# A change to a kernel

A Trainium2 kernel in Tile. Each change is traced through the code before it is run; then its result is given, and at the end why.

## The inputs

From the reference program:

~~~python
D_MODEL = 1024
BATCH = 1
SEQ = 1024
DEPTH = 1
GRID_W = 64
CTX_LEN = 256
MIX_WIDTH = D_MODEL
POOL_WIDTH = MIX_WIDTH // 2
N_POOL_GROUPS = 4
POOL_GROUP_DIM = POOL_WIDTH // N_POOL_GROUPS
POOL_WINDOWS = (2, 4, 8, 16)
ATTN_WIDTH = MIX_WIDTH - POOL_WIDTH
N_HEADS = 8
HEAD_DIM = ATTN_WIDTH // N_HEADS
NA_KH = 8
NA_KW = 16
NA_QB = 16
NA_KB = 32
NA_NCB = GRID_W // NA_QB
D_FF = 4 * D_MODEL
N_MOD = 6
EPS = 1e-6
kernel_name = 'hybrid_pool_natten_dit_block'
_drawn_inputs = setup_inputs
def setup_inputs(seed: int = 0) -> dict:
    key = jax.random.key(seed)
    ks = jax.random.split(key, 17)
    D = D_MODEL
    nrm = jax.random.normal
    return {
        'x': nrm(ks[0], (BATCH, SEQ, D), jnp.float32),
        'c': nrm(ks[1], (BATCH, D), jnp.float32),
        'ctx': nrm(ks[2], (BATCH, CTX_LEN, D), jnp.float32),
        'c_ctx': nrm(ks[3], (D,), jnp.float32),
        'w_mod': nrm(ks[4], (DEPTH, D, N_MOD * D), jnp.float32) * (0.5 * D ** -0.5),
        'b_mod': nrm(ks[5], (DEPTH, N_MOD * D), jnp.float32) * 0.02,
        'g_pre_mix': 1.0 + 0.1 * nrm(ks[6], (DEPTH, D), jnp.float32),
        'g_post_mix': 1.0 + 0.1 * nrm(ks[7], (DEPTH, D), jnp.float32),
        'g_pre_mlp': 1.0 + 0.1 * nrm(ks[8], (DEPTH, D), jnp.float32),
        'g_post_mlp': 1.0 + 0.1 * nrm(ks[9], (DEPTH, D), jnp.float32),
        'w_in': nrm(ks[10], (DEPTH, D, POOL_WIDTH + 3 * ATTN_WIDTH), jnp.float32) * D ** -0.5,
        'pool_w': nrm(ks[11], (DEPTH, N_POOL_GROUPS, POOL_GROUP_DIM, POOL_GROUP_DIM), jnp.float32) * POOL_GROUP_DIM ** -0.5,
        'pool_scale': 1.0 + 0.1 * nrm(ks[12], (DEPTH, POOL_WIDTH), jnp.float32),
        'rpb': 0.1 * nrm(ks[13], (DEPTH, N_HEADS, 2 * NA_KH - 1, 2 * NA_KW - 1), jnp.float32),
        'w_out': nrm(ks[14], (DEPTH, MIX_WIDTH, D), jnp.float32) * MIX_WIDTH ** -0.5,
        'w_mlp_in': nrm(ks[15], (DEPTH, D, D_FF), jnp.float32) * D ** -0.5,
        'w_mlp_out': nrm(ks[16], (DEPTH, D_FF, D), jnp.float32) * D_FF ** -0.5,
    }
def setup_inputs(seed=0):
    import zlib
    import numpy as np
    out = dict(_drawn_inputs(seed))
    spreads = {}
    factors = {'rpb': 8.0}
    for name, (base, spread) in spreads.items():
        noise = np.random.default_rng([zlib.crc32(name.encode()), seed]).standard_normal(out[name].shape)
        drawn = base * np.exp(spread * noise) if base else spread * noise
        out[name] = __import__('jax').numpy.asarray(drawn.astype(out[name].dtype))
    for name, factor in factors.items():
        out[name] = (out[name] * factor).astype(out[name].dtype)
    return out
~~~

## The kernel

This version passes the check below. Parts that the changes do not touch are left out, as marked.

~~~python
from contextlib import ExitStack, contextmanager
from itertools import chain, islice
import numpy as np
import concourse.bass as bass
import concourse.tile as tile
from concourse import mybir
from concourse.masks import make_identity
from concourse._compat import with_exitstack
F32 = mybir.dt.float32
F32R = mybir.dt.float32r
AF = mybir.ActivationFunctionType
ALU = mybir.AluOpType
# ... lines 13 to 22 left out
HD = 64
# ... lines 24 to 29 left out
QR, QC = 16, 8
NM = GW // QC
NLOC = 3 * P
NKEY = NLOC + CTX
# ... lines 34 to 50 left out
        lo, hi = w // 2, w - 1 - w // 2
# ... lines 52 to 64 left out
def hybrid_block(ctx, tc, x, ctx_in, w_mod, b_mod, gp1, gp2, w_in, pool_w, rpb, w_out, w1, w2, vectors,
                 mask, edge, out):
    nc = tc.nc
    sub, mul, add = ALU.subtract, ALU.mult, ALU.add
    const = ctx.enter_context(tc.tile_pool(name="const", bufs=1))
    wraw = ctx.enter_context(tc.tile_pool(name="wraw", bufs=4))
    whl = ctx.enter_context(tc.tile_pool(name="whl", bufs=8))
# ... lines 72 to 76 left out
    def sm(name, n, bufs=1):
        return small.tile([P, n], F32, tag=name.split("_")[0], name=name, bufs=bufs)
# ... lines 79 to 81 left out
    def in_order(*engines):
# ... lines 83 to 85 left out
        yield last
        assert nc.cur_bb is block
        for i in block.bb.instructions[n:]:
            if i.engine in engines:
                if i.engine in last:
                    tc.add_manual_dep(i, last[i.engine].name,
                                      mybir.DependencyInfo(mybir.DependencyClass.NoSync, mybir.DependencyReason.DATA),
                                      reason="order")
                last[i.engine] = i
    tiles = lambda a: a.rearrange("(r m c) d -> m r c d", r=QR, m=NM)
# ... lines 96 to 103 left out
        nc.scalar.activation(junk, src, AF.Square, scale=D ** -0.5, accum_out=ms)
    def rsqrt_of(name, ms, more=None):
        v = sm(f"v{name}", 1, 4)
        if more is None:
# ... lines 108 to 110 left out
        r = sm(f"r{name}", 1, 4)
        nc.gpsimd.tensor_tensor(r, v, nhalf, ALU.pow)
        return r
    def high_part(src, hi, factor=1.0):
        if factor == 1.0:
            nc.scalar.copy(hi, src)
        else:
            nc.scalar.activation(hi, src, AF.Copy, scale=factor)
    def low_part(src, hi, lo, factor=1.0):
        if factor == 1.0:
            nc.vector.tensor_tensor(lo, src, hi.bitcast(F32), sub)
        else:
            nc.vector.scalar_tensor_tensor(lo, src, factor, hi.bitcast(F32), mul, sub)
    def split(src, hi, lo, factor=1.0):
        high_part(src, hi, factor)
        low_part(src, hi, lo, factor)
# ... lines 127 to 131 left out
    def step_split(src, hi, lo, factor=1.0):
# ... lines 133 to 142 left out
    def high_low(name, raw, factor=1.0):
        hi = whl.tile([P, 1024], F32R, tag="hl", name=f"{name}h")
        lo = whl.tile([P, 1024], F32R, tag="hl", name=f"{name}l")
        split(raw, hi, lo, factor)
        return hi, lo
    def add_to(to, more):
        nc.gpsimd.dma_start(to, more, accum_op=add)
# ... lines 150 to 157 left out
    def modulated(tmp, name, src, scale, shift, hi, lo, n, on_act=False, kept=None):
        h = tmp.tile([P, 512], F32, tag="t", name=f"{name}t", bufs=7)[:, :n] if kept is None else kept
        if on_act:
            nc.scalar.activation(h, src, AF.Identity, bias=shift, scale=scale)
            nc.scalar.copy(hi, h)
# ... lines 163 to 165 left out
        nc.vector.tensor_tensor(lo, h, hi.bitcast(F32), sub)
# ... lines 167 to 175 left out
    def mod_sum(name, c, alloc, sT):
        acc = mod_begin(name, c, alloc)
        yield acc
        for k in range(KT):
            mod_add(acc, mod_part(name, c, k), sT, k)
            yield acc
# ... lines 182 to 208 left out
    with tc.tile_pool(name="ps1", bufs=6, space=PSUM) as ps1, tc.tile_pool(name="tmp1", bufs=3) as tmp:
# ... lines 210 to 241 left out
        se = sm("se", 16)
# ... lines 243 to 249 left out
        def squares(name, t):
            jk = page(f"jk{name}")
            ms = sm(f"ms_{name}", 1, 4)
# ... lines 253 to 264 left out
        def by_bands(copy, h, ks):
            for k in ks:
                if xT[k] is None:
                    xT[k] = page(f"xT{k}")
                to = xT[k].rearrange("p (m r c) -> p m r c", m=NM, r=QR)[:, :, 8 * h : 8 * h + 8]
                copy(to, pts[h][k].rearrange("p (r m c) -> p m r c", m=NM, c=QC))
        on_act, on_dve = nc.scalar.copy, nc.vector.tensor_copy
# ... lines 272 to 312 left out
        def mod_kept(q, pm):
            mr = tmp.tile([P, 256], F32, tag="mrow", name=f"mrow{q}", bufs=2)
            nc.scalar.copy(mr, pm[:, :256])
# ... lines 316 to 321 left out
        def shift_scale(q, mr):
# ... lines 323 to 327 left out
            for v in range(2):
# ... lines 329 to 332 left out
                else:
                    nc.vector.scalar_tensor_tensor(s1[v][:, hs], pv[:, 0, v], -1.0, b_sh[:, hs], mul, sub)
# ... lines 335 to 351 left out
        def kept_sums(b, j):
            if up[j] is None:
                up[j] = page(f"u{j}")
            nc.scalar.copy(up[j].rearrange("p (r m c) -> p m r c", r=QR, m=NM)[:, 4 * b : 4 * b + 4],
# ... lines 356 to 360 left out
        wu0h, wu0l = (whl.tile([P, 1024], F32R, tag="hl", name=f"wu0{n}") for n in "hl")
# ... lines 362 to 368 left out
        nc.scalar.copy(wu0h, raw_u[0])
# ... lines 370 to 373 left out
        nc.vector.tensor_tensor(wu0l, raw_u[0], wu0h.bitcast(F32), sub)
# ... lines 375 to 407 left out
        def stored_sum(name, place, a, b):
            stored[name] = dram.tile([P, 4, 512], F32, tag=f"tok{name}", name=f"tok{name}")
            for i, (to, ai, bi) in enumerate(zip(quarter(place), quarter(a), quarter(b))):
                nc.vector.tensor_tensor(to, ai, bi, add)
                nc.sync.dma_start(stored[name][:, i], to)
                yield
# ... lines 414 to 431 left out
        for _ in stored_sum("S1", "A22", "A21", "A22"):
            pass
# ... lines 434 to 436 left out
        for _ in stored_sum("S3", "A21", "A21", "A11"):
            pass
        combined_more("T1", "B11")
        sums = chain(stored_sum("S2", "A11", "A22", "A11"), stored_sum("S4", "A12", "A12", "A11"))
        for _ in islice(sums, 4):
            pass
# ... lines 443 to 462 left out
        for what, n in (("w", 0), ("c", 0), ("c", 1), ("s", 2), ("c", 2), ("c", 3), ("w", 1), ("c", 4), ("c", 5), ("w", 2),
# ... lines 464 to 469 left out
            else:
                for _ in islice(sums, n):
                    pass
        for j in (2, 3):
            kept_sums(1, j)
        for _ in sums:
            pass
        rest = []
        def background(n):
            for _ in range(n):
                while rest:
                    try:
                        next(rest[0])
                        break
                    except StopIteration:
                        rest.pop(0)
        accs = {}
        kept_row = dram.tile([P, D], F32, tag="row", name="row")
        def mod_parts(name, c, n):
            accs[name] = mod_begin(name, c, page)
            yield
            for k in range(n):
# ... lines 492 to 494 left out
                yield
        def column_sums(name, acc, to, bank):
            nc.scalar.copy(acc[:, :256], mod_sums_of(name, acc, bank))
            mod_out(name, acc)
            nc.gpsimd.dma_start(to, gates[name].rearrange("o (k p) -> p (o k)", p=P))
# ... lines 500 to 508 left out
        pwh, pwl = (tmp.tile([P, 512], F32R, tag=f"pw{n}", name=f"pw{n}", bufs=1) for n in "hl")
        dT = []
        def pooled(g, up):
# ... lines 512 to 531 left out
            nc.vector.scalar_tensor_tensor(dp[:, lo : SEQ - hi], cur[:, : SEQ - w + 1], 1.0 / w,
                                           up[:, lo : SEQ - hi], mul, sub)
            nc.vector.tensor_tensor(ed[:, :lo], ed[:, :lo], edg[:, g, :lo], mul)
            nc.vector.tensor_tensor(dp[:, :lo], ed[:, :lo], up[:, :lo], sub)
            if hi:
                nc.vector.tensor_tensor(ed[:, 8 : 8 + hi], ed[:, 8 : 8 + hi], edg[:, g, 8 : 8 + hi], mul)
                nc.vector.tensor_tensor(dp[:, SEQ - hi :], ed[:, 8 : 8 + hi], up[:, SEQ - hi :], sub)
# ... lines 539 to 553 left out
        def context_kept(j):
            nc.scalar.copy(kc[:, j], pkc[j][:, :CTX])
# ... lines 556 to 581 left out
        def pool_mixed(g):
            mp = mix["A11"][g] = wraw.tile([P, 1024], F32R, tag="raw", name=f"mix0_{g}")
            split(pools[g][:, :512], mp[:, :512], mp[:, 512:], -1.0)
        def difference_split(g):
            dT.append([])
            for b in range(2):
# ... lines 588 to 590 left out
                split(differences[g][:, 4 * b : 4 * b + 4], bands(hi), bands(lo))
# ... lines 592 to 595 left out
        with tc.issue_after(last[ET.DVE]), tc.issue_after(last[ET.Activation]):
            for i in range(2):
                ps = bank(f"pvc{i}")
                token_group(ps, wgt, ctx_tok(i))
                nc.scalar.copy(vcp[:, i * 512 : (i + 1) * 512], ps)
                if i == 0:
                    difference(1)
                    split(pwt.rearrange("p g d -> p (g d)"), pwh, pwl)
# ... lines 604 to 614 left out
        def token_operand(name, raw):
            rows_of[name] = []
            for i in range(4):
                h = page(f"{name}h{i}", F32R)
                split(raw[i], h[:, :512], h[:, 512:])
                rows_of[name].append((h[:, :512], h[:, 512:]))
                yield
        order = ("B11", "B21", "T2", "T1", "B22")
        pairs = [(n, of) for n in order for of in "KQ"] + [("T3", "K"), ("T4", "K"), ("T3", "Q"), ("T4", "Q")]
        raws, weights = {}, {}
        def pair_load(i):
            n, of = pairs[i]
            raws[i] = load(f"w{of}{n}", combined[n, of] if (n, of) in combined else weight_block(n, of))
        def pair_split(i):
            n, of = pairs[i]
            scale = 1.0 if of == "K" else -HD ** -0.5
            weights[n, of] = high_low(f"w{of}{n}", raws.pop(i), scale if n == "B11" else -scale)
        rows = [("sc", 4, k) for k in range(4, KT)] + [("a", 2, k) for k in range(KT)]
        def row_load(i):
            raws[rows[i]] = mod_part(*rows[i])
        def row_sum(i):
            name, _, k = rows[i]
            if name not in accs:
                accs[name] = mod_begin(name, 2, page)
            mod_add(accs[name], raws.pop(rows[i]), sx, k)
        plan = ("ww", "wr", "wr", "wr", "r", "wr", "r", "wr", "r", "w", "", "wr", "", "wr", "r", "w", "r", "w", "", "w", "", "w")
        turns = {"w": iter([(pair_load, pair_split, i) for i in range(len(pairs))]),
                 "r": iter([(row_load, row_sum, i) for i in range(len(rows))])}
        ring = [next(turns[c]) for c in "".join(plan)]
        assert next(turns["r"], None) is None and next(turns["w"], None) is None
        loads, uses = iter(ring), iter(ring)
        def fetch(n=1):
            for get, _, i in islice(loads, n):
                get(i)
        def use(step):
            for _, put, i in islice(uses, len(plan[step + 1]) if step + 1 < len(plan) else 0):
                put(i)
                fetch()
        def seventh(ps, j, a, w, begin):
            hi, lo = w
            for k in range(4):
                o = k * 256 + j * P
                three(ps, hi[:, o : o + P], lo[:, o : o + P], *rows_of[a][k], begin and k == 0, k == 3, more=not begin)
        vp = [page(f"v{i}") for i in range(4)]
        sraw = {}
        for n, m in enumerate((4, 5, 6, 7, 0, 1, 2, 3)):
            ps = bank(f"pv{m}")
            token_group(ps, wgt, lat_tok(m // 4, m % 4))
            nc.scalar.copy(vp[m // 2][:, (m % 2) * 512 : (m % 2) * 512 + 512], ps)
            with in_order(ET.SP) as loaded:
                background(2 if n < 3 else 1 if n < 7 else 0)
            if 2 <= n < 6:
                difference_split(n - 2)
            if n == 1:
                with tc.issue_after(last[ET.SP]):
                    sraw["S2"] = token_raw("S2")
            if 3 <= n < 7:
                pool_out(n - 3)
            if n == 0:
                combined_more("T2", "T1")
            if n == 4:
                with tc.issue_after(loaded[ET.SP]):
                    combined_copy("T3", "B22")
                    combined_copy("T4", "B21")
            if n == 6:
                combined_more("T3", "B12")
                combined_more("T4", "T2")
            if n == 6:
                fetch(4)
                for _ in token_operand("S2", sraw["S2"]):
                    pass
                sraw["S1"] = token_raw("S1")
        vb = [vp[m // 2][:, (m % 2) * 512 : (m % 2) * 512 + 512] for m in range(NM)]
        tabs, msk = [], []
        def mask_page():
            mskp = page("msk")[:, : 2 * NLOC]
            nc.sync.dma_start(mskp, mask)
            msk.append(mskp.rearrange("p (a i r c) -> p a i r c", a=2, i=3, r=QR))
        def tables(j):
            if j < 2:
                tabs.append([page(f"tab{j}{e}") for e in range(2)])
                for t in tabs[j]:
                    nc.gpsimd.memset(t[:, NLOC:NKEY], 0.0)
            u = wraw.tile([P, 1024], F32, tag="raw", name="U0w") if j == 0 else page(f"U{j}")
            u = u.rearrange("p (e t) -> p e t", e=2)
            for e in range(2):
# ... lines 701 to 706 stand in the diff
                for a, o in ((1, 0), (0, NKEY)):
                    for i in range(3):
# ... lines 709 to 714 stand in the diff
            name = f"{'k' if to is keys else 'q'}P{j}_{b}"
# ... lines 716 to 723 stand in the diff
            if of == "K":
                if kT[j] is None:
                    kT[j] = page(f"kT{j}")
                return kT[j][:, b * 512 : (b + 1) * 512]
            if qT[j][b] is None:
                i = j - j % 2
                qp = page(f"q{b}_{i}")
                qT[i][b], qT[i + 1][b] = qp[:, :512], qp[:, 512:]
            return query(j, b)
        operand = {"P1": ("A11", "B11"), "P2": ("A12", "B21"), "P6": ("S2", "T2"), "P5": ("S1", "T1"), "P3": ("S4", "B22"),
                   "P7": ("S3", "T3"), "P4": ("A22", "T4")}
        def kept_product(name, of, j, src):
            out = lambda i, b: result(of, i + j, b)
            if of == "Q":
                src = by_tile(src)
            if name == "P1":
                nc.scalar.copy(out(0, 1), src)
            elif name == "P2":
                nc.scalar.copy(out(0, 0), src)
            elif name == "P6":
                nc.vector.tensor_tensor(out(0, 1), src, out(0, 1), add)
            elif name == "P5":
                nc.vector.tensor_tensor(out(2, 1), out(0, 1), src, sub)
            elif name == "P3":
                nc.vector.tensor_tensor(out(2, 0), src, out(0, 1), sub)
            elif name == "P7":
                nc.vector.tensor_tensor(out(2, 1), out(2, 1), src, sub)
            else:
                nc.vector.tensor_tensor(out(0, 1), src, out(0, 1), sub)
        def half_product(name, of, j, banks):
            a, w = operand[name]
            seventh(banks[j], j, a, weights[w, of], name not in ("P2", "P3", "P4"))
        products = [(n, of) for n in ("P1", "P2", "P6", "P5", "P3") for of in "KQ"] + [("P7", "K"), ("P4", "K")]
        pool_order.__exit__(None, None, None)
        with in_order(ET.PE, ET.Pool, ET.Activation, ET.DVE, ET.SP) as pooling:
            banks = {of: [bank(f"p{of}{j}") for j in range(2)] for of in "KQ"}
            use(-1)
            for step, (n, of, j) in enumerate([(n, of, j) for n, of in products for j in range(2)]):
                half_product(n, of, j, banks[of])
                use(step)
                if step in (5, 9, 17):
                    name = {5: "S1", 9: "S4", 17: "S3"}[step]
                    parts = token_operand(name, sraw[name])
                if step in (5, 7, 9, 11, 17, 19):
                    next(parts)
                    next(parts)
                if step in (7, 11):
                    name = {7: "S4", 11: "S3"}[step]
                    sraw[name] = token_raw(name)
# ... lines 773 to 779 stand in the diff
                kept_product(n, of, j, banks[of][j])
                if step == 10:
                    kcs += [page(f"kc{n}", F32R) for n in "hl"]
                    split(kcp, *kcs)
                if step == 20:
                    parts_of(keys, 0, 0)
                if step == 22:
                    parts_of(queries, 0, 0, True)
    with (
        tc.tile_pool(name="ps_s", bufs=2, space=PSUM) as ps_s,
        tc.tile_pool(name="ps_o", bufs=1, space=PSUM) as ps_o,
        tc.tile_pool(name="att", bufs=1) as att,
    ):
        bank = lasting
        units = [(j, m) for j in range(4) for m in range(NM)]
        probs, least, sums, shares, turns, turned, fifths, heads = {}, {}, {}, {}, {}, {}, {}, {}
        pa, pz = (ps_o.tile([P, 512], F32, tag=n, name=n) for n in ("pa", "pz"))
        sides = (pa[:, 256:448], pz[:, :192])
        def scores(i):
            j, m = units[i]
            inner = 0 < m < NM - 1
            n = NKEY if inner else 4 * P
            o = 1 if m == 0 else 0
            q = queries[j, m // 4]
            ck = [a[:, j * CTX : (j + 1) * CTX] for a in kcs]
            cols = slice((m % 4) * P, (m % 4 + 1) * P)
            heads = [slice(e * HD, (e + 1) * HD) for e in range(2)]
            S = [ps_s.tile([P, 1024], F32, tag="S", name=f"S{j}_{m}_{e}") for e in range(2)]
            t0, t1 = (m - 1, m + 2) if inner else (m + o - 1, m + o + 1)
            at = 128 if inner else 256
            local = []
            for b in range(2):
                b0, b1 = max(t0, 4 * b), min(t1, 4 * b + 4)
                if b0 < b1:
                    local.append((at + (b0 - t0) * P, [a[:, (b0 - 4 * b) * P : (b1 - 4 * b) * P] for a in keys[j, b]]))
            parts = local + [(512, ck)] if inner else [(0, ck)] + local
            for c0, k in parts:
                for n_q, n_k in ((0, 0), (0, 1), (1, 0)):
                    for e, hs in enumerate(heads):
                        nc.tensor.matmul(S[e][:, c0 : c0 + k[0].shape[1]], q[n_q][hs, cols], k[n_k][hs],
                                         start=(n_q + n_k == 0), stop=(n_q == 1))
            halves = lambda a: a.rearrange("p (a b) -> p a b", a=2)
            for e in range(2):
                t = tabs[j % 2][e]
                sp = att.tile([P, NKEY], F32, tag="sp", name=f"sp{j}_{m}_{e}", bufs=6)[:, :n]
                if inner:
                    s, bt, to = S[e][:, 128:768], t[:, :NKEY], sp
                else:
                    s, to = halves(S[e][:, 0:512]), halves(sp)
                    if o:
                        bt = halves(t[:, 2 * P : 8 * P])[:, :, P:]
                    else:
                        bt = halves(t[:, NLOC : NLOC + 512])
                nm = sm(f"nm_{i}_{e}", 1, 6)
                nc.vector.tensor_tensor_reduce(out=to, in0=s, in1=bt, scale=1.0, scalar=BIG, op0=add, op1=ALU.min,
                                               accum_out=nm)
                probs[i, e] = sp
                least[i, e] = nm
        def exps(i, e):
            if e == 0:
                sums[i] = sm(f"su_{i}", 2, 4)
# ... lines 841 to 850 stand in the diff
            t = [bank(f"T{i}_{h}") for h in range(2)]
            turned[i] = t
            halves = [slice(h * HD, (h + 1) * HD) for h in range(2)]
            def both(to, src):
                for h, hs in enumerate(halves):
                    nc.tensor.transpose(to(h), src(hs), ident[hs, hs])
            both(lambda h: sides[h][:, :HD], lambda hs: shares[i][hs])
            for e in range(2 if inner else 0):
                both(lambda h: sides[h][:, (e + 1) * HD : (e + 2) * HD], lambda hs: probs[i, e][hs, 4 * P : 5 * P])
            for c in range(4):
                for e in range(2):
                    o = (4 * e + c) * HD
                    both(lambda h: t[h][:, o : o + HD], lambda hs: probs[i, e][hs, c * P : (c + 1) * P])
        def fifth_kept(i):
            n = (3 if 0 < units[i][1] < NM - 1 else 1) * HD
            fifths[i] = att.tile([P, 384], F32, tag="px", name=f"px{i}", bufs=4).rearrange("p (h t) -> p h t", h=2)
            for h in range(2):
                nc.scalar.copy(fifths[i][:, h, :n], sides[h][:, :n])
        def turn_kept(i, h, copy):
            if h == 0:
                turns[i] = page(f"pt{i}").rearrange("p (e i t) -> p e i t", e=2, i=4)
            copy(turns[i].rearrange("p e i t -> p (e i) t")[:, :, h * HD : (h + 1) * HD],
                 turned[i][h].rearrange("p (a t) -> p a t", a=8))
        def values(i):
            j, m = units[i]
            vc = [vcp[:, 0:512], vcp[:, 512:1024]]
            if 0 < m < NM - 1:
                vs = vb[m - 1 : m + 2] + vc
            else:
                o = 1 if m == 0 else 0
                vs = vc + vb[m + o - 1 : m + o + 1]
            cols = slice((i % 2) * P, (i % 2 + 1) * P)
            for c, v in enumerate(vs):
                for e in range(2):
                    f = (2 * j + e) * HD
                    nc.tensor.matmul(pa[e * HD : (e + 1) * HD, cols], v[:, f : f + HD],
                                     turns[i][:, e, c] if c < 4 else fifths[i][:, :, (e + 1) * HD : (e + 2) * HD],
                                     start=(c == 0), stop=(c == len(vs) - 1))
        def weighed(i):
            j, m = units[i]
            if m == 0:
                heads[j] = page(f"f{j}")
            to = heads[j].rearrange("p (m h t) -> p m h t", h=2, t=HD)[:, m, ::-1, ::-1]
            nc.vector.tensor_tensor(to, pa[:, (i % 2) * P : (i % 2 + 1) * P].rearrange("p (h t) -> p h t", h=2),
                                    fifths[i][:, :, :HD], mul)
        N = len(units)
        kks = (0, 1, 2, 3)
        raw_o, wo = {}, {}
        LOADS, HALVES = (8, 16, 26, 28), (12, 14, 20, 22, 32, 33, 33, 34)
        lows = []
        def high(src, hi, lo):
            nc.scalar.copy(hi, src)
            lows.append(lambda: nc.vector.tensor_tensor(lo, src, hi.bitcast(F32), sub))
        def low():
            while lows:
                lows.pop(0)()
        def mixed_split(j):
            mp = mix["A12"][j] = page(f"mix0_{4 + j}", F32R)
            high(heads[j][:, :512], mp[:, :512], mp[:, 512:])
        def weight_split(n):
            kk, cs = kks[n // 2], slice(n % 2 * 512, n % 2 * 512 + 512)
            if n % 2 == 0:
                wo[kk] = [whl.tile([P, 1024], F32R, tag="hl", name=f"wo0_{kk}{x}") for x in "hl"]
            hi, lo = wo[kk]
            high(raw_o[0, kk][:, cs], hi[:, cs], lo[:, cs])
        def weight_load(h, kk):
            raw_o[h, kk] = page(f"wor{h}_{kk}")
            nc.sync.dma_start(raw_o[h, kk].rearrange("p (a f) -> p a f", a=2), pair(w_out, kk, h * 512, 512))
        ssm = [sm(f"ssm{h}", NT) for h in range(2)]
        mp1 = {}
        def out_sums(ps, a, w, t, begin):
            for k in range(4):
                mp = mix[a][k]
                three(ps, mp[:, t * P : (t + 1) * P], mp[:, 512 + t * P : 512 + (t + 1) * P],
                      wk(w, k, 0, 0, 512), wk(w, k, 1, 0, 512), begin and k == 0, k == 3, more=not begin)
        def out_kept(h, t, ps, jk):
            hs = slice(h * 512, (h + 1) * 512)
            if t not in mp1:
                mp1[t] = page(f"mp1_{t}")
            mean_square(jk, ps, ssm[h][:, t : t + 1])
            nc.vector.tensor_tensor(mp1[t][:, hs], ps, G1[:, hs], mul)
        def out_operand(name, k, src):
            mp = mix[name][k] = page(f"{name}_{k}", F32R)
            split(src, mp[:, :512], mp[:, 512:])
        def halves_of(name):
            both = [page(f"{name}{i}") for i in range(2)]
            return [both[t // 2][:, (t % 2) * 512 : (t % 2) * 512 + 512] for t in range(4)]
        both = [page(f"ss{i}") for i in range(2)]
        sa2 = [both[k // 2][:, (k % 2) * 512 : (k % 2) * 512 + 512] for k in range(4)]
        s3, s1a = [p[:, :512] for p in pools], [p[:, 512:] for p in pools]
        def out_load(name, row, col, pool=None):
            raw = page(name) if pool is None else pool.tile([P, 1024], F32, tag="raw", name=name)
            nc.sync.dma_start(halved(raw), out_block(row, col))
            return raw
        halved = lambda t: t.rearrange("p (a f) -> p a f", a=2)
        out_block = lambda kk, col: pair(w_out, kk, col * 512, 512)
        first_pool = in_order(ET.Pool)
        first_pool.__enter__()
        last_queries = [bank(f"pqv{j}") for j in range(2)]
        with in_order(ET.PE, ET.Activation, ET.DVE, ET.SP) as projected:
# ... lines 951 to 973 stand in the diff
                    t1 = [out_load(f"to1_{kk}w", kk, 1) for kk in (0, 1)]
                    b22 = [out_load(f"bo22_{kk}w", kk, 1) for kk in (2, 3)]
                    t3 = [out_load(f"to3_{kk}w", kk, 1) for kk in (2, 3)]
                    for to, kk in zip(t1, (0, 1)):
                        add_to(halved(to), out_block(kk, 0))
                if i == N - 2:
                    G1 = gate_page("a")
                if i > 3:
                    weighed(i - 4)
                    if i % 8 == 3:
                        j = i // 8 - 1
                        add_to(s1a[j], heads[j][:, 512:])
                        add_to(sa2[j], heads[j][:, 512:])
                rest_of_bank = lambda name: pz[:, 256:]
                if i == 0:
                    gain = mod_gain(gp1, att.tile([P, 256], F32, tag="gp", name="gpa"), nc.sync)
                if i == 4:
                    mod_gate("a", accs["a"], gain, rest_of_bank)
                    mod_out("a", accs["a"])
                    accs["sh"] = page("accsh2")
                    nc.sync.dma_start(accs["sh"], kept_row)
                if i == 5:
                    column_sums("sc", accs["sc"], scale2, rest_of_bank)
                if i == 8:
                    column_sums("sh", accs["sh"], s2, rest_of_bank)
                if i in (1, 2):
                    with tc.issue_after(pooling[ET.Pool]):
                        for k in (2 * i - 2, 2 * i - 1):
                            add_to(s3[k], s1a[k])
                if i in (5, 6):
                    for k in (2 * i - 10, 2 * i - 9):
                        nc.sync.dma_start(sa2[k], s3[k])
                if 8 < i < N and i % 8 == 7:
                    j = i // 8 - 1
                    add_to(heads[j][:, :512], sa2[j])
                low()
                if i > 0 and i % 8 == 0:
                    mixed_split(i // 8 - 1)
                for n, at in enumerate(HALVES):
                    if at == i:
                        weight_split(n)
                if i < N:
                    scores(i)
                else:
                    t = i - N
                    if t == 0:
                        x, s1 = [], halves_of("so1_")
                    if t % 2 == 0:
                        xs = ps_s.tile([P, 1024], F32, tag="S", name=f"pox{t}")
                        x += [xs[:, :512], xs[:, 512:]]
                    out_sums(x[t], "A11", wo, t, True)
                    nc.scalar.copy(s1[t], x[t])
                if 1 < i <= N + 1:
                    turn(i - 2)
                    fifth_kept(i - 2)
                if i < N:
                    exps(i, 0)
                if 1 < i <= N + 1:
                    turn_kept(i - 2, 0, nc.scalar.copy)
                if i < N:
                    exps(i, 1)
                if 1 < i <= N + 1:
                    turn_kept(i - 2, 1, nc.vector.tensor_copy)
                if i < 2:
                    last_query("P4", i)
                if 0 < i <= N:
# ... lines 1040 to 1045 stand in the diff
            for t in range(4):
                out_sums(x[t], "A12", [wo[2], wo[3]], t, False)
            t2 = [out_load(f"to2_{kk}w", kk, 1, wraw) for kk in (2, 3)]
            t4 = [out_load(f"to4_{kk}w", kk, 0, wraw) for kk in (2, 3)]
            for i in range(2):
                add_to(t2[i], t1[i])
            add_to(heads[3][:, :512], sa2[3])
            for i in range(2):
                add_to(halved(t3[i]), out_block(i, 1))
            for i in range(2):
                add_to(t4[i], t2[i])
            first_pool.__exit__(None, None, None)
            wt1 = [high_low(f"to1_{t}", t1[t]) for t in range(2)]
            junk = lambda t: att.tile([P, NKEY], F32, tag="sp", name=f"jo0_{t}", bufs=6)[:, :512]
            out_operand("S2", 0, sa2[0])
            out_kept(0, 0, x[0], junk(0))
            out_operand("S2", 1, sa2[1])
            out_operand("S1", 3, s1a[3])
            out_kept(0, 1, x[1], junk(1))
            out_operand("S2", 2, sa2[2])
            out_operand("S2", 3, sa2[3])
            for t in (2, 3):
                out_kept(0, t, x[t], junk(t))
    with tc.tile_pool(name="ps2", bufs=6, space=PSUM) as ps2:
      def bank(name):
          if name[:3] == "phv" or name in ("poz_0", "poz_1") or name[:2] in ("px", "py") and name[-2:] in ("_3", "_7"):
              return lasting(name)
          return ps2.tile([P, 512], F32, tag="mm", name=name)
      with ExitStack() as tmp2:
        tmp = tmp2.enter_context(tc.tile_pool(name="tmp2", bufs=4))
        out_weights = lambda name, raw: [high_low(f"{name}_{i}", r) for i, r in enumerate(raw)]
        def out_junk(h, t):
            return tmp.tile([P, 512], F32, tag="t", name=f"jo{h}_{t}")
        def out_less(h, t, a, b):
            c = tmp.tile([P, 512], F32, tag="z", name=f"co{h}_{t}", bufs=7)
            nc.vector.tensor_tensor(c, a, b, sub)
            return c
        def out_square(h, t, c):
            mean_square(out_junk(h, t), c, ssm[h][:, t : t + 1])
        def out_gated(h, t, c):
            if t not in mp1:
                mp1[t] = page(f"mp1_{t}")
            hs = slice(h * 512, (h + 1) * 512)
            nc.vector.tensor_tensor(mp1[t][:, hs], c, G1[:, hs], mul)
        def out_bank_sums(name, a, w):
            ps = [bank(f"{name}_{t}") for t in range(4)]
            for t in range(4):
                out_sums(ps[t], a, w, t, True)
            return ps
        x1d = [dram.tile([P, D], F32, tag=f"x1_{t}", name=f"x1_{t}") for t in range(NT)]
        rows, root = {}, {}
        def row_load(t):
            rows[t] = page(f"xr{t}")
            nc.sync.dma_start(rows[t], xg[t])
        def row_root(t):
            root[t] = rsqrt_of(f"m_{t}", ssm[0][:, t : t + 1], ssm[1][:, t : t + 1])
        def row_added(t):
            xt = rows[t]
            nc.vector.scalar_tensor_tensor(xt, mp1[t], root[t], xt, mul, add)
            nc.gpsimd.dma_start(x1d[t], xt)
            if t < 4:
                row_squared(t)
        def row_squared(t):
            root[t] = sm(f"sx_{t}", 1, 4)
            mean_square(mp1[t], rows[t], root[t])
        def row_second(t):
            root[t] = rsqrt_of(f"n_{t}", root[t])
        def row_scaled(t):
            nc.vector.tensor_scalar_mul(mp1[t], rows[t], root[t])
        first_order = in_order(ET.PE)
        first = first_order.__enter__()
        s5, u2 = halves_of("so5_"), s1
        with tc.issue_after(projected[ET.DVE]), tc.issue_after(projected[ET.Activation]), in_order(ET.Activation, ET.DVE) as added:
            z = out_bank_sums("poz", "S1", wt1)
            wt2 = out_weights("to2", t2)
            y = out_bank_sums("poy", "S2", wt2)
            for k in range(4):
                out_operand("S4", k, heads[k][:, :512])
                if k == 1:
                    nc.scalar.copy(s5[0], z[0])
            for k in range(4):
                out_operand("S3", k, s3[k])
                if k < 3:
                    nc.scalar.copy(s5[k + 1], z[k + 1])
            wb22 = out_weights("bo22", b22)
            for t in range(4):
                out_operand("A22", t, heads[t][:, 512:])
                nc.vector.tensor_tensor(u2[t], y[t], u2[t], add)
                nc.vector.tensor_tensor(s5[t], u2[t], s5[t], sub)
# ... lines 1135 to 1167 left out
        less_a2, less_s2 = sm("na2", 8), sm("ns2", 8)
# ... lines 1169 to 1229 left out
        def row_steps():
            yield
            gate_steps(1, 7)
            gate_steps(0, 4)
            yield
            row_root(4)
            gate_steps(0, 5)
            yield
            row_added(4)
            row_root(5)
            yield
# ... lines 1241 to 1243 left out
            yield
# ... lines 1245 to 1248 left out
            yield
# ... lines 1250 to 1253 left out
            yield
# ... lines 1255 to 1257 left out
            yield
            row_second(6)
            row_squared(7)
            yield
            row_scaled(6)
            row_second(7)
            yield
            row_scaled(7)
            yield
# ... lines 1267 to 1269 left out
        def second_steps(b12, b22):
# ... lines 1271 to 1278 left out
            for kp in range(2):
                combined(kp)
                yield
            for name in ("T2", "T1", "T3", "B22", "T4"):
                for kp in range(2):
                    token_part(name, kp, source[name][kp])
                    yield
# ... lines 1286 to 1293 left out
        def weight_parts(p, which):
# ... lines 1295 to 1305 left out
            for n in which:
                if n == "S2":
                    combined("S1", a[1, 0], a[1, 1], add)
                    combined("S2", made["S1"], a[0, 0], sub)
                elif n == "S3":
                    combined("S3", a[0, 0], a[1, 0], sub)
                elif n == "S4":
                    combined("S4", made["S2"], a[0, 1], sub)
                k = {"A11": (0, 0), "A12": (0, 1), "A22": (1, 1)}.get(n)
                src = a[k] if k else made[n]
                w = whl.tile([P, 1024], F32R, tag="hl", name=f"wp{n}_{p}")
                step_split(src, blocks(w[:, :512]), blocks(w[:, 512:]), -1.0 if n in ("A12", "A22") else 1.0)
                yield w
# ... lines 1319 to 1330 left out
        later, fixed = [], []
        def flush():
            now, later[:] = later[:], []
            for f in now:
                f()
        def defer(f, *args):
            if fixed:
                later.append(lambda: f(*args))
# ... lines 1339 to 1342 left out
        def early_sequence():
            for p in range(0, EARLY, 2):
                both = [weight_parts(q, ("A11", "A12")) for q in (p, p + 1) if q < EARLY]
                for _ in range(2):
                    for g in both:
                        yield next(g)
        def sequence():
            for p in range(NPAIR):
                yield from weight_parts(p, ("S2", "S1", "S3", "S4", "A22") if p < EARLY else
# ... lines 1352 to 1355 left out
        def step(ps, name, begin):
            more()
            product(ps, ready.pop(0), name, begin)
            flush()
        def first_kept(p, x):
# ... lines 1361 to 1365 left out
            nc.scalar.copy(s1, x)
# ... lines 1367 to 1388 left out
        def combine_hidden(p, r11, r21, r22, sa, sb):
            nc.vector.tensor_tensor(sa[:, :512], r21, r22, add)
            nc.vector.tensor_tensor(sb[:, :512], r11, r21, sub)
            nc.vector.tensor_tensor(sa[:, 512:], sa[:, :512], r11, sub)
# ... lines 1393 to 1395 left out
        def combine_last(p, r12, sa, sb):
            nc.vector.tensor_tensor(sb[:, 512:], r12, sa[:, 512:], sub)
# ... lines 1398 to 1402 left out
        def block_pair(p, ahead, final=False):
# ... lines 1404 to 1409 left out
            if p < SPILLED:
                u2 = s1 = spilled.pop()
# ... lines 1412 to 1419 left out
            nc.scalar.copy(c22, z)
# ... lines 1421 to 1423 left out
            nc.vector.tensor_tensor(c22, v, c22, sub)
# ... lines 1425 to 1433 left out
            nc.vector.tensor_tensor(c12, u2, z, sub)
# ... lines 1435 to 1465 left out
        def split_pages(name, raw):
            hi, lo = page(f"{name}h", F32R), page(f"{name}l", F32R)
            split(raw, hi, lo)
# ... lines 1469 to 1476 left out
        def operands(name, g, made=None):
# ... lines 1478 to 1483 left out
            if name == "P6":
                b12, b22 = wcols("b12", 0, 1, g), wcols("b22", 1, 1, g)
                nc.vector.tensor_tensor(t1[g], b12, t1[g], sub)
                t2[g] = page(f"t2_{g}")
                nc.vector.tensor_tensor(t2[g], b22, t1[g], sub)
# ... lines 1489 to 1491 left out
            if name == "P7":
                b12, b22 = wcols("b12", 0, 1, g), wcols("b22", 1, 1, g)
                nc.vector.tensor_tensor(b12, b22, b12, sub)
# ... lines 1495 to 1498 left out
            nc.vector.tensor_tensor(b21, b21, t2[g], sub)
# ... lines 1500 to 1508 left out
        def prepare():
            i = coming.pop(0) if coming else None
# ... lines 1511 to 1514 left out
        with tc.issue_after(added[ET.DVE]), tc.issue_after(added[ET.Activation]), in_order(ET.Activation, ET.DVE) as first_part:
# ... lines 1516 to 1518 left out
            for p in range(0, EARLY, 2):
                for sum in (1, 2):
                    for q in (p, p + 1):
# ... lines 1522 to 1529 left out
                        next(between, None)
                        if sum == 1:
                            ending = lambda q=q: early.update({q: first_kept(q, xs[q])})
# ... lines 1533 to 1546 left out
        assert next(row_b, None) is None
        first_order.__exit__(None, None, None)
        fixed.append(True)
        with tc.issue_after(first[ET.PE]), in_order(ET.PE, ET.Activation, ET.DVE, ET.SP):
# ... lines 1551 to 1565 left out
            def group(ps, name, g, more=False, last=False):
                prepare()
                for t in range(4):
                    token_sums(ps, t, [made.pop((name, g)) if t == 3 else made[name, g]], g == 0 and not more,
                               last or g == NG - 1, more)
            sq = [sm(f"sy{h}", NT) for h in range(2)]
# ... lines 1572 to 1588 left out
            def finish(m, h, src, xt, cuts, more=None):
                if more is not None:
# ... lines 1591 to 1605 left out
            for t in range(4):
                nc.scalar.copy(s1[t], x[t])
# ... lines 1608 to 1629 left out
            for t in range(4):
                nc.scalar.copy(s5[t], z[t])
# ... lines 1632 to 1681 left out
~~~

## The check

Each version is built for the chip and then run in the instruction-level simulator with its race detector on. The run must end, and the outputs must be finite and agree with the reference within bounds. A version can fail by a data race, a semaphore race, a deadlock, NaN or inf, wrong values, a read of memory that it has not written, or a refusal by the build. The simulator fills memory that was never written with NaN and refuses most reads of bytes that still belong to an earlier tile. Tile gives a tile its slot at its first write; tiles of one tag take their slots in the order in which the code first writes them, while other ready work may be reordered; a deadlock over slots is found when the kernel is built.

## Change 1, to the kernel above

~~~diff
--- before.py
+++ after.py
@@ -701,6 +701,7 @@
                 base = rpb.offset + (2 * j + e) * TR * TC
                 nc.sync.dma_start(u[:, e, :ULEN], bass.AP(tensor=rpb.tensor, offset=base,
                                                                  ap=[[TC, QR], [1, QC], [1, ULEN]]))
+            yield
             for e in range(2):
                 uv = u[:, e, : QR * TC].rearrange("p (r c) -> p r c", c=TC)
                 t = tabs[j % 2][e]
@@ -709,6 +710,7 @@
                         nc.gpsimd.tensor_tensor(
                             t[:, o + i * P : o + (i + 1) * P].rearrange("p (r c) -> p r c", c=QC),
                             msk[0][:, a, i], uv[:, :, i * QC : (i + 1) * QC], sub)
+                    yield
         kT, qT = [None] * 4, [[None] * 2 for _ in range(4)]
         keys, queries, kcs = {}, {}, []
         def parts_of(to, j, b, small=False, engine=None):
@@ -716,8 +718,11 @@
             src = kT[j][:, b * 512 : (b + 1) * 512] if to is keys else qT[j][b]
             t = whl.tile([P, 1024], F32R, tag="hl", name=name) if small else page(name, F32R)
             hi, lo = to[j, b] = t[:, :512], t[:, 512:]
-            nc.scalar.copy(hi, src)
-            (engine or nc.vector).tensor_tensor(lo, src, hi.bitcast(F32), sub)
+            if engine is None:
+                split(src, hi, lo)
+            else:
+                engine.tensor_copy(hi, src)
+                engine.tensor_tensor(lo, src, hi.bitcast(F32), sub)
         by_tile = lambda t: t.rearrange("p (m t) -> p m t", t=P)
         query = lambda j, b: by_tile(qT[j][b])[:, :, ::-1]
         def result(of, j, b):
@@ -773,7 +778,8 @@
                 if step == 14:
                     mask_page()
                 if step == 20:
-                    tables(0)
+                    for _ in tables(0):
+                        pass
                 if step in (21, 22):
                     for g in range(2):
                         pool_mixed(2 * (step - 21) + g)
@@ -841,10 +847,10 @@
             sp = probs[i, e]
             nc.scalar.activation(sp, sp, AF.Exp, bias=least[i, e], scale=-1.0, accum_out=sums[i][:, e : e + 1])
         def share(i):
-            ri = sm(f"ri_{i}", 2, 2)
+            ri = sm(f"ri_{i}", 2, 3)
             nc.vector.reciprocal(ri, sums[i])
             shares[i] = att.tile([P, P], F32, tag="ri", name=f"rb{i}", bufs=2)
-            nc.vector.tensor_copy(shares[i].rearrange("p (e t) -> p e t", e=2),
+            nc.gpsimd.tensor_copy(shares[i].rearrange("p (e t) -> p e t", e=2),
                                   ri.rearrange("p (e o) -> p e o", o=1).to_broadcast([P, 2, HD]))
         def turn(i):
             inner = 0 < units[i][1] < NM - 1
@@ -951,23 +957,23 @@
             def last_query(n, j):
                 half_product(n, "Q", j, last_queries)
                 kept_product(n, "Q", j, last_queries[j])
+            early_parts = [(keys, 0, 1, True), (keys, 1, 0, True), (queries, 1, 0, True), (keys, 1, 1),
+                           (keys, 2, 0, True), (queries, 2, 0, True)]
+            for p in early_parts[:3]:
+                parts_of(*p)
             for j in range(2):
                 last_query("P7", j)
-            parts_of(keys, 0, 1, True)
-            parts_of(queries, 1, 0, True)
-            parts_of(keys, 1, 0, True)
-            parts_of(keys, 1, 1)
-            later = [(to, 2, b, True) for b in range(2) for to in (keys, queries)]
-            later += [(to, 3, b, False) for b in range(2) for to in (keys, queries)]
+                for p in early_parts[3 + 2 * j : 5 + 2 * j]:
+                    parts_of(*p)
+            parts_at = {1: (queries, 0, 1)}
+            parts_at.update({i: (to, j, b, j == 2, nc.gpsimd) for i, to, j, b in
+                             ((6, queries, 1, 1), (7, keys, 2, 1), (8, queries, 2, 1), (9, keys, 3, 0),
+                              (14, keys, 3, 1), (15, queries, 3, 0), (16, queries, 3, 1))})
+            coming_tables = iter(())
             for i in range(N + 4):
-                if i == 2:
-                    for j in range(2):
-                        parts_of(queries, j, 1)
-                if 3 <= i < 7:
-                    for _ in range(2):
-                        parts_of(*later.pop(0), nc.gpsimd)
-                if i < N and units[i][1] == 2 and units[i][0] < 3:
-                    tables(units[i][0] + 1)
+                if i < N and units[i][1] == 1 and units[i][0] < 3:
+                    coming_tables = tables(units[i][0] + 1)
+                next(coming_tables, None)
                 if i in LOADS:
                     weight_load(0, kks[LOADS.index(i)])
                 if i == N:
@@ -1040,6 +1046,8 @@
                     share(i - 1)
                 if 2 < i <= N + 2:
                     values(i - 3)
+                if i in parts_at:
+                    parts_of(*parts_at[i])
                 if i > N:
                     out_operand("S1", i - N - 1, s1a[i - N - 1])
             low()
~~~

### Trace

1. Hunks in order.
- `tables` becomes a generator: one yield after the two `u` loads, one after each `(a, o)` pass, five in all. It touches `tabs`, `msk` and the `U{j}` page.
- `parts_of`: with no engine it calls `split` (ScalarE copy, VectorE subtract). With an engine, both the copy and the subtract go to that engine.
- Step 20 drains `tables(0)`.
- `share`: `ri` goes from 2 to 3 slots, and the broadcast copy moves from VectorE to GpSimd.
- Early splits are reordered around `last_query("P7", j)`. The rest are spread by `parts_at`. Tables start at m == 1 and advance once a trip.
- `parts_of(*parts_at[i])` stands after `values(i - 3)`.

2. Tables by hand. At i=1, `coming_tables = tables(1)`. `next` runs to the first yield: two pages, memsets of columns 384:640, loads of U1. Trips 2, 3, 4, 5 do e0/a1, e0/a0, e1/a1, e1/a0, and trip 6 ends it. `scores(8)` is the first reader of `tabs[1]`. tables(2) starts at i=9 and writes `tabs[0]` on trips 10 to 13; the last j=0 reader is `scores(7)`, the first j=2 reader `scores(16)`. tables(3) starts at 17 and writes `tabs[1]` on 18 to 21, between `scores(15)` and `scores(24)`. No generator is replaced unfinished, and the memset columns are not overwritten (384 columns from 0 and from 640). Tile orders write after read on the reused pages.

3. Are operands ready before each split?
- keys(0,1) and keys(1,1) take P4 K, finished at steps 22 and 23.
- keys(1,0) and queries(1,0) take P2; keys(2,0) and queries(2,0) take P3. These are also done before the early splits.
- queries(0,1) needs `last_query("P4", 0)` at i=0 and is split at i=1.
- queries(1,1) needs P4 at i=1 and is split at 6.
- queries(2,1) and queries(3,1) need P7 Q, in the prologue; they are split at 8 and 16.

No split takes an unfinished sum.

4. Are splits there before the scores?
- queries(0,1): i=1 against scores(4). keys(0,1): early against scores(3).
- queries(1,1): 6 against 12. keys(1,1): early against 11.
- keys(2,1): 7 against 19. queries(2,1): 8 against 20.
- keys(3,0): 9 against 24. queries(3,0): 15 against 24.
- keys(3,1): 14 against 27. queries(3,1): 16 against 28.

All sixteen dictionary entries exist when read; (0,0) of both comes from steps 20 and 22.

5. Slots of tag `hl`, 8 in all. Before the prologue T3Q and T4Q hold 4 and queries(0,0) holds 1. `early_parts[:3]` adds 3, which makes 8, using what T3K and T4K gave back. After P7 j=0, the slice `[3:5]` has keys(1,1), a page, and keys(2,0), small: a ninth tile. Does this lock? It waits for a T3Q slot, whose last readers are the matmuls of `half_product("P7", "Q", 1, ...)`, later in the code. Those are on TensorE, behind only other TensorE work. They read weights, S3 rows and bank pqv1, all ready without the keys(2,0) copy. The kept product of j=1 is on VectorE behind the keys(2,0) subtract, but the matmuls do not await it. The chain is PE, then ACT, then DVE, with no return arc. queries(2,0) takes the second T3Q slot.

6. `hl` later. T4Q goes after i=1 and queries(0,0) after scores(3), so three are free for keys(2,1) at 7 and queries(2,1) at 8. At i=12 `weight_split(0)` wants 2: live are keys(1,0) and four of j=2, leaving 3. At i=20 it wants 2: keys(2,0), keys(2,1), queries(2,1) and two `wo` tiles are live, 5. At 32 and 33 the `wo` tiles reach 8, with all keys and queries gone.

7. Pages. Raw kT[3] and the two q pages of j=2,3 live longer, while four split pages of j=3 come later. U3 and msk now last to i=21 instead of 18. Could `heads[2]` at i=20 wait for them? Beyond vp, vcp and pools, i=20 holds about 22 pages: 4 splits, 4 tables, msk, U, 3 heads, 2 mix, 1 wor, 2 pt, 2 kc, 2 ss. A shortage would close a ring: VectorE `weighed`, GpSimd table pass, `share`, reciprocal. Steps 17 to 19 of the products hold S4 and S3 (8 pages), raw k and q (8), kc (2), msk and accumulators (about 3), plus A22 rows and raw S3 if those are pages: at least 21, likely above 25. The definition of `page` and its count are left out, so this stays a risk, not a finding.

8. tab1 and U1 are now first written at i=1, ahead of `last_query("P4", 1)`. If they waited for A22 rows, the release is TensorE work at i=1 after scores(1), which reads `tabs[0]` nowhere and needs only bank S slots. The VectorE reads that free those use `tabs[0]`, already built. GpSimd's `share(0)`, behind the memset, is wanted first by `turn(0)` at i=2. No ring.

9. `share` on GpSimd: `ri` and `shares` are SBUF, so the rule in the Trainium skill's GPSIMD Engine Reference that this engine has no PSUM access is kept. Each core copies its own partitions. `shares[i-1]` is written at trip i and read by `turn(i-1)` at i+1; with two slots it reuses that of i-3, read at i-1. Three `ri` slots loosen the reciprocal.

10. `engine.tensor_copy(hi, src)`: hi is an F32R half page, src an SBUF half page, both 512 wide. The subtract reads hi afterwards on the same engine, and Tile orders the pair. Whether GpSimd rounds into F32R exactly as ScalarE does, the Trainium skill does not say; the low part is taken from the stored hi, so hi + lo still gives src.

11. GpSimd order: accumulating DMAs at 11, 15 and so on wait for `weighed` calls that stand before them in the code; a share behind them is needed only by later turns. Dependencies run forward in code.

12. Weighing. No race, unwritten read or wrong value was found. The riskiest new access is keys(2,0) claiming a ninth `hl` slot; the P7 j=1 matmuls close it by releasing T3Q unaided. What remains is the unseen page count, which would appear as a deadlock at build. The forecast is a pass.

Verdict before the run: it passes the check (chance of passing: 78 in 100).

### Result

The version passed the check.

## Why change 1 passed

A near version deadlocked:

~~~text
DeadlockException: Deadlock detected!
Tile kP2_1_2136 (needed by I-2137, InstTensorCopy from kernel.py::116) is waiting for a slot of tag 'hl' of pool 'whl' (bufs=8); all of that tag's slots are held by kP0_1_2092, kP1_0_2095, kP2_0_2117, qP0_0_2057, qP1_0_2098, qP2_0_2133, wQT4h_1992, wQT4l_1993.
Tile S0_1_0_2192 (needed by I-2194, InstMatmult from kernel.py::825) is waiting for a slot of tag 'S' of pool 'ps_s' (bufs=2); all of that tag's slots are held by S0_0_0_2144, S0_0_1_2145.
If the tiles on a line above must be live at the same time, raise bufs= for their tag or give some of them another tag.
  line 1687, in kernel: with tile.TileContext(nc) as tc:
~~~

From that version to this one:

~~~diff
--- before.py
+++ after.py
@@ -959,5 +959,5 @@
                 kept_product(n, "Q", j, last_queries[j])
             early_parts = [(keys, 0, 1, True), (keys, 1, 0, True), (queries, 1, 0, True), (keys, 1, 1),
-                           (keys, 2, 0, True), (queries, 2, 0, True), (keys, 2, 1, True)]
+                           (keys, 2, 0, True), (queries, 2, 0, True)]
             for p in early_parts[:3]:
                 parts_of(*p)
@@ -966,7 +966,8 @@
                 for p in early_parts[3 + 2 * j : 5 + 2 * j]:
                     parts_of(*p)
-            parts_at = {0: (queries, 2, 1, True), 7: (queries, 1, 1, False, nc.gpsimd)}
-            parts_at.update({i: (to, 3, b, False, nc.gpsimd) for i, to, b in
-                             ((10, keys, 0), (13, keys, 1), (17, queries, 0), (18, queries, 1))})
+            parts_at = {1: (queries, 0, 1)}
+            parts_at.update({i: (to, j, b, j == 2, nc.gpsimd) for i, to, j, b in
+                             ((6, queries, 1, 1), (7, keys, 2, 1), (8, queries, 2, 1), (9, keys, 3, 0),
+                              (14, keys, 3, 1), (15, queries, 3, 0), (16, queries, 3, 1))})
             coming_tables = iter(())
             for i in range(N + 4):
@@ -1048,6 +1049,4 @@
                 if i in parts_at:
                     parts_of(*parts_at[i])
-                if i == 1:
-                    parts_of(queries, 0, 1)
                 if i > N:
                     out_operand("S1", i - N - 1, s1a[i - N - 1])
~~~

The tightest place is tag `hl` of `whl`, 8 slots. After `early_parts[:3]` the live tiles are the T3 Q and T4 Q pairs, `queries` (0,0), `keys` (0,1), `keys` (1,0) and `queries` (1,0): 8. The later small splits `keys` (2,0) and `queries` (2,0) take the T3 Q pair, whose last readers are the P7 matmuls for j=1. Those need nothing from these splits.

The near version put a seventh entry, `(keys, 2, 1, True)`, before the loop. Its message lists the eight tiles live by then: `keys` and `queries` (2,0) have replaced the T3 Q pair, and `wQT4h` and `wQT4l` are still among them. The T4 Q pair is released only by `last_query("P4", 1)` at i=1, which `in_order` keeps on TensorE behind `scores(1)`. `scores(1)` waits for `S`, held by `S0_0_0` and `S0_0_1`. Their reader, `tensor_tensor_reduce`, is ordered on VectorE behind the `keys` (2,1) subtract, which needs the copy I-2137. The last arcs come from the code, since the message names only the two waits.

Here `early_parts` ends at `queries` (2,0), and `keys` (2,1) is split at i=7 on `nc.gpsimd`, after the T4 Q release. The deciding rule comes from code and message: a tile whose slot is freed only by work ordered behind its own first write never gets it.

The trace in hindsight. Step 5 decided it: it finds the full tag, the ninth tile and T3 Q as an unaided release. Step 6 gives the T4 Q release time, "after i=1", which makes `keys` (2,1) at 7 safe, though the ring that an earlier split would close is not traced. Step 6 undercounts with "three are free for keys(2,1) at 7". `parts_at` runs after `scores(7)`, the last reader of `keys` (0,1), so only `keys` and `queries` (1,0) and (2,0) are live and four are free. Steps 7 and 8 rested on the left-out definition of `page`. The pass settles both doubts about a page deadlock, and shows step 10's F32R copy on GpSimd acceptable to build and simulator. Step 10 calls `hi` a half page throughout, but for `keys` and `queries` (2,1), split with `small` true, it is half of an `hl` tile. The chip was not run.

To carry over. When splits are moved across a loop whose engines are held in code order, list the live tiles of the full tag at each new first write, and check that the release it needs is not ordered behind that write through another engine or a PSUM slot.
